# A change to a kernel

A Trainium2 kernel in raw Bass. Each change is traced through the code before it is run; then its result is given, and at the end why.

## The inputs

From the reference program:

~~~python
D_MODEL = 1024
BATCH = 1
SEQ = 512
DEPTH = 2
CTX_LEN = 256
GRID_W = 64
N_MIXERS = 2
N_CONV_LAYERS = (DEPTH + 1) // 2
N_RET_LAYERS = DEPTH // 2
CONV_WIDTH = 31
RET_HEADS = 4
RET_DK = D_MODEL // RET_HEADS
RET_DV = D_MODEL // RET_HEADS
RET_QK = RET_HEADS * RET_DK
RET_V = RET_HEADS * RET_DV
RET_IN = 2 * RET_QK + 3 * RET_V
RET_CHUNK = 128
FFN_DIM = ((8 * D_MODEL // 3 + 127) // 128) * 128
FFN_CONV_WIDTH = 3
ROPE_BASE = 10000.0
NORM_EPS = 1e-6
GN_EPS = 1e-5
kernel_name = "hybrid_conformer_retention_dit"
_drawn_inputs = setup_inputs
def setup_inputs(seed: int = 0) -> dict:
    key = jax.random.key(seed)
    ks = jax.random.split(key, 32)
    f32 = jnp.float32
    d, f = D_MODEL, FFN_DIM
    na, nb = N_CONV_LAYERS, N_RET_LAYERS
    def nrm(k, shape, scale):
        return jax.random.normal(k, shape, f32) * scale
    base_decay = jnp.asarray(np.log(-np.log(1.0 - 2.0 ** (-5.0 - np.arange(RET_HEADS)))), dtype=f32)
    return {
        "x": nrm(ks[0], (BATCH, SEQ, d), 1.0),
        "c": nrm(ks[1], (BATCH, d), 1.0),
        "ctx": nrm(ks[2], (BATCH, CTX_LEN, d), 1.0),
        "c_ctx": nrm(ks[3], (d,), 1.0),
        "ada_w": nrm(ks[4], (DEPTH, d, 6 * d), 0.5 * d ** -0.5),
        "ada_b": nrm(ks[5], (DEPTH, 6 * d), 0.01),
        "norm1_g": 1.0 + nrm(ks[6], (DEPTH, d), 0.02),
        "norm2_g": 1.0 + nrm(ks[7], (DEPTH, d), 0.02),
        "conv_pw1_w": nrm(ks[8], (na, d, 2 * d), d ** -0.5),
        "conv_pw1_b": nrm(ks[9], (na, 2 * d), 0.01),
        "conv_dw_w": nrm(ks[10], (na, CONV_WIDTH, d), CONV_WIDTH ** -0.5),
        "conv_dw_b": nrm(ks[11], (na, d), 0.01),
        "conv_ln_g": 1.0 + nrm(ks[12], (na, d), 0.02),
        "conv_ln_b": nrm(ks[13], (na, d), 0.01),
        "conv_pw2_w": nrm(ks[14], (na, d, d), d ** -0.5),
        "conv_pw2_b": nrm(ks[15], (na, d), 0.01),
        "ret_w_in": nrm(ks[16], (nb, d, RET_IN), d ** -0.5),
        "ret_w_out": nrm(ks[17], (nb, RET_V, d), RET_V ** -0.5),
        "ret_decay_f": base_decay[None, :] + nrm(ks[18], (nb, RET_HEADS), 0.01),
        "ret_decay_b": base_decay[None, :] + nrm(ks[19], (nb, RET_HEADS), 0.01),
        "ret_gn_f": 1.0 + nrm(ks[20], (nb, RET_V), 0.02),
        "ret_gn_b": 1.0 + nrm(ks[21], (nb, RET_V), 0.02),
        "ffn_w_in": nrm(ks[22], (DEPTH, d, 2 * f), d ** -0.5),
        "ffn_dw_w": nrm(ks[23], (DEPTH, FFN_CONV_WIDTH, f), FFN_CONV_WIDTH ** -0.5),
        "ffn_dw_b": nrm(ks[24], (DEPTH, f), 0.01),
        "ffn_w_out": nrm(ks[25], (DEPTH, f, d), f ** -0.5),
        "final_g": 1.0 + nrm(ks[26], (d,), 0.02),
    }
def setup_inputs(seed=0):
    import zlib
    import numpy as np
    out = dict(_drawn_inputs(seed))
    spreads = {}
    factors = {'ada_b': 2.978,
     'norm1_g': 5.068,
     'norm2_g': 6.264,
     'conv_pw1_b': 8.0,
     'conv_dw_b': 8.0,
     'conv_ln_g': 8.0,
     'conv_ln_b': 8.0,
     'conv_pw2_b': 8.0,
     'ret_gn_f': 8.0,
     'ret_gn_b': 8.0,
     'ffn_dw_b': 8.0,
     'final_g': 2.792}
    for name, (base, spread) in spreads.items():
        noise = np.random.default_rng([zlib.crc32(name.encode()), seed]).standard_normal(out[name].shape)
        drawn = base * np.exp(spread * noise) if base else spread * noise
        out[name] = __import__('jax').numpy.asarray(drawn.astype(out[name].dtype))
    for name, factor in factors.items():
        out[name] = (out[name] * factor).astype(out[name].dtype)
    return out
~~~

## The kernel

This version passes the check below. Parts that the changes do not touch are left out, as marked.

~~~python
from contextlib import ExitStack
import concourse.bass as bass
from concourse import mybir
F32 = mybir.dt.float32
F32R = mybir.dt.float32r
ALU = mybir.AluOpType
ACT = mybir.ActivationFunctionType
ds = bass.ds
P = 128
D = 1024
KT = D // P
LAT, CTX = 512, 256
TOK = LAT + CTX
LT, CT = LAT // P, CTX // P
PART = CTX
DEPTH = 2
F = ((8 * D // 3 + 127) // 128) * 128
FT = F // P
TAPS = 31
PAD = TAPS // 2
CTX_PAD = PAD + LAT + PAD + 1
CTX_OUT = CTX_PAD - PAD
OUTW = CTX_OUT + CTX
HALF = OUTW // 2
# ... lines 25 to 31 left out
CHUNKS = [FT - 16, 8, 8]
RING = 4
PW1, PW2 = 0, KT
FFN0 = PW2 + KT // 2
# ... lines 36 to 41 left out
NORM_PARTS = [0, 3, 3, 3, 2, 2]
PARTS_BEFORE = [sum(NORM_PARTS[:n]) for n in range(7)]
# ... lines 44 to 81 left out
FIRST_GROUPS = 4
# ... lines 83 to 85 left out
MOD_TILES = 48
MOD_BUFS = 2
MOD_JOBS = [(j, v) for j in range(2 * KT) for v in range(2)] + [(j, 0) for j in range(2 * KT, MOD_TILES)]
MOD_SLOTS = FT - 2
# ... lines 90 to 94 left out
def backbone(nc, x_cols, params, ada_groups, ada_cols, c_rows, w_units, decay_f, decay_b, gn_f, gn_b, eye, ages, tri_low, tri_up, rope_row, rope_col, token_cols, out_cols_major, out):
    with ExitStack() as stack:
# ... lines 97 to 108 left out
        rstd = sb("rstd", [P, TOK])
# ... lines 110 to 115 left out
        mean_of = sb("mean_of", [P, P])
# ... lines 117 to 127 left out
        with ExitStack() as ph:
            conv = sb("conv", [P, KT, OUTW], F32, ph)
# ... lines 130 to 133 left out
            prod = sb("prod", [P, PROD_RING, HALF + 1], F32, ph)
            odd_row = sb("odd_row", [P, 2, HALF + 1], F32, ph)
            even_diag = sb("even_diag", [P, PE_EVEN[1], P], F32, ph)
            tap_even = sb("tap_even", [P, 2, HALF + 1], F32, ph)
            tap_sum = sb("tap_sum", [P, 2, HALF], F32, ph)
# ... lines 139 to 141 left out
        with ExitStack() as ph:
# ... lines 143 to 145 left out
            mod_tile = sb("mod_tile", [P, MOD_BUFS, D], F32, ph)
# ... lines 147 to 171 left out
        def in_tiles(buf):
            return buf.rearrange("p f (a n) -> p (f a) n", n=CTX)
# ... lines 174 to 184 left out
        def conv_rows(b):
            return conv[:, b, :].rearrange("p (m f) -> p f m", f=2)
        def ada_row(m):
            if isinstance(m, int) and m < 4:
                return rstd[:, 0:GROUP * P]
# ... lines 190 to 197 left out
        cosd = rstd[:, 0:LAT]
# ... lines 199 to 215 left out
            return decay_rounded[:, at // 4, at % 4 * P:(at % 4 + 1) * P]
        otok = w_raw[:]
        out_rstd = tok_rstd[:, 0:2]
        tok_std_row = tok_st[:]
        ps = stack.enter_context(nc.psum_tensor("ps", [P, 8, 512], F32))
        tok_sums = ps[:, 5, 0:6]
        x_squares = conv[:, KT - 1, 0:TOK]
        rstd_rows = ps[:, 3:5, :].rearrange("p a b -> p (a b)")[:, 0:TOK]
        sum_acc, even_acc = ps[:, 3, 0:HALF], ps[:, 4, 0:HALF + 1]
        sum_part, odd_part = ps[:, 1, 0:HALF], ps[:, 5, 0:HALF]
        def diagonal(n):
            return conv[:, KT - 1, n * P:(n + 1) * P] if n < 6 else ada_row0[:, (n - 6) * P:(n - 5) * P]
        def odd_weight(j, b):
            col = DW_W + KT * (2 * j + 1) + b
            return par[:, col:col + 1]
        def even_weight(j, b):
            col = DW_W + KT * 2 * j + b
            return par[:, col:col + 1]
        def sum_weight(j, b):
# ... lines 235 to 239 left out
        unit_done = sem("unit_done")
        slot_read = [sem("slot_read0"), sem("slot_read1")]
# ... lines 242 to 282 left out
        conv_ready = sem("conv_ready")
# ... lines 284 to 288 left out
        mod_tile_in = [sem(f"mod_tile_in{n}") for n in range(MOD_BUFS)]
        mod_job = sem("mod_job")
# ... lines 291 to 296 left out
        h_lo_ready = sem("h_lo_ready")
        sig_ready = sem("sig_ready")
# ... lines 299 to 347 left out
        FIRST_CTX = [ps[:, 2, 0:CTX], ps[:, 6, 0:CTX]]
        def part(t):
            return slice(t * PART, (t + 1) * PART)
        def groups(both):
            return [(0, LATS), (1, CTXS)] if both else [(0, LATS)]
        def stat_bank(norm, t):
            bank = (1, 5, 1)[t] if norm < 2 else 6 + (PARTS_BEFORE[norm] + t) % 2
            return ps[:, bank, 0:PART]
# ... lines 356 to 362 left out
        def conv_part(j, t):
            return conv[:, j, t * PART:(t + 1) * PART] if t < 2 else conv[:, j, CTX_OUT:OUTW]
# ... lines 365 to 369 left out
        def xg(t, j):
            if t:
                return X[:, j, CTXS]
            return m32[:, j // 3, (j % 3) * PART:(j % 3 + 1) * PART] if j < 6 else sq[:, j - 6, CTXS]
        def last_slot(s, n):
            return ps[:, 3 * ((s + n) % 2) + min(n // 2, 2), 0:PART]
        def prods_of(b):
            return PRODS - (LAST_ODD if b == KT - 1 else 0)
        def add_at(b, n):
            return (PRODS - 1) * b + n - 1
        def squared(t, j):
            return prod[:, j % 4, 0:PART] if t and j >= 4 else norm_buf[j % 4][:, part(t)]
        def xn(j, cols=slice(0, TOK)):
# ... lines 383 to 388 stand in the diff
                .then_inc(ada_first_in[m], 16)
        def raw_loads(unit):
            return unit // RING + (0 if unit % RING < 2 else 1)
        @block.sync
        def _(sp):
            sp.dma_start(par[:], params).then_inc(par_in, 16)
            for n in range(KT // 2):
                sp.dma_start(X[:, 2 * n:2 * n + 2, :], x_cols[:, 2 * n:2 * n + 2, :]).then_inc(x_in[n], 16)
            sp.dma_start(ident[:], eye).then_inc(eye_in, 16)
            for dst, src in ((rrow[:], rope_row), (rcol[:], rope_col), (tcol[:], token_cols),
                             (decay_log[:, 0:HEADS], decay_f.to_broadcast([P, HEADS])),
                             (decay_log[:, HEADS:], decay_b.to_broadcast([P, HEADS]))):
                sp.dma_start(dst, src).then_inc(consts_in, 16)
            def load(unit, r, kt=KT):
                if isinstance(unit, int):
                    src = w_units[unit, :, 0:kt * P]
                else:
                    src = w_units[ds(unit, 1), :, 0:kt * P].rearrange("a p n -> p (a n)")
                if not (isinstance(unit, int) and unit < RING):
                    sp.wait_ge(lo_ready, unit - (RING - 1))
                sp.dma_start(w_raw[:, r, 0:kt * P], src).then_inc(raw_ready[r], 16)
            def load_range(first, n, kt=KT):
                with sp.Fori(0, n // 4) as i:
                    for u in range(4):
                        load(4 * i + (first + u), (first + u) % RING, kt)
            def load_ffn(first):
                for n in CHUNKS:
                    load_range(2 * first, 2 * n)
                    load_range(2 * first + 2 * n, KT, n)
                    first += n + 4
            def load_group(m):
                for half in range(2):
                    sp.wait_ge(ada_done, 2 * m - (1 if m > 5 else 3) + half)
                    sp.dma_start(ada[:, half], ada_groups[m, half].rearrange("p (k n) -> p k n", n=GROUP * P)) \
                        .then_inc(ada_in[half], 16)
            sp.wait_ge(ada_done, 6)
# ... lines 425 to 438 stand in the diff
                sp.wait_ge(out_scaled, j + 2)
                sp.dma_start(out_cols_major[:, j:j + 2, 0:PART], X[:, j:j + 2, 0:PART]).then_inc(stored, 16)
            for half in range(2):
                sp.wait_ge(out_by_act, half + 1)
                sp.dma_start(out[0:P, out_cols(half)], otok[:, 2, out_cols(half)]).then_inc(stored, 16)
                sp.wait_ge(out_by_dve, half + 1)
                sp.dma_start(out[P:PART, out_cols(half)], otok[:, 3, out_cols(half)]).then_inc(stored, 16)
            sp.wait_ge(stored, 16 * KT)
        @block.gpsimd
        def _(pool):
            nc.gpsimd.memset(mean_of[:], 1.0 / D).then_inc(filled, 1)
# ... lines 450 to 467 left out
            def add_products(b, ns):
                row = odd_row[:, b % 2, 0:HALF]
                for n in ns:
# ... lines 471 to 474 left out
                    nc.gpsimd.tensor_tensor(row, row, prod[:, at % PROD_RING, 0:HALF], ALU.add).then_inc(prod_added, 1)
            def finish_rows(b):
# ... lines 477 to 479 left out
                nc.gpsimd.tensor_tensor(conv_rows(b)[:, 0, :], tap_even[:, p, 0:HALF], odd_row[:, p, 0:HALF], ALU.add) \
                    .then_inc(row_step, 1)
                pool.wait_ge(row_step, 2 * b + 1)
                nc.gpsimd.tensor_tensor(odd_row[:, p, 0:HALF], odd_row[:, p, 0:HALF], tap_even[:, p, 1:HALF + 1], ALU.add) \
# ... lines 484 to 486 left out
                nc.gpsimd.tensor_tensor(conv_rows(b)[:, 1, :], tap_sum[:, p, :], odd_row[:, p, 0:HALF], ALU.subtract) \
                    .then_inc(conv_ready, 1)
# ... lines 489 to 498 left out
            pool.wait_ge(h_lo_ready, KT * (PARTS_BEFORE[1] + 1))
            pool.wait_ge(slot_read[1], S_LN // 2 + 1)
            for j in range(POOL_CENTERS):
                nc.gpsimd.tensor_tensor(conv_part(j, 2), conv_part(j, 2), rstd[:, part(2)], ALU.subtract) \
                    .then_inc(ctx_centered, 1)
            for j in range(KT):
                pool.wait_ge(ctx_centered, j + 1)
                square_centered(2, j)
# ... lines 507 to 516 stand in the diff
                    for dst, src in ((iota, ages), (tlow, tri_low), (tup, tri_up)):
                        pool.dma_start(dst[:], src).then_inc(ages_in, 16)
                else:
                    pool.wait_ge(y_step, 3 * h)
                for n, g in enumerate((gn_f, gn_b)):
                    pool.dma_start(gn_row[:, n, :], g[:, h * DH:(h + 1) * DH].to_broadcast([P, DH])) \
                        .then_inc(gn_in, 16)
            pool.wait_ge(rstd_ready, PARTS_BEFORE[5] + 1)
            pool.wait_ge(first_xg_ready, KT)
            for j in range(KT):
                nc.gpsimd.tensor_tensor(X[:, j, part(0)], xg(0, j), rstd[:, part(0)], ALU.mult).then_inc(out_scaled, 1)
        @block.tensor
        def _(pe):
            def mm(o, a, b, first, last):
                return nc.tensor.matmul(o, a, b, start=first, stop=last, skip_group_check=True)
# ... lines 532 to 537 left out
            def unit_product(unit, r, kt, src, streams, ready=None, done=unit_done, k0=0, k1=None, first_done=None):
                s_hi, s_lo = src
                pe.wait_ge(lo_ready, unit + 1)
                for n, (o, toks) in enumerate(streams):
                    for k in range(k0, kt if k1 is None else k1):
# ... lines 543 to 545 left out
                        for a, b in ((a_hi, s_hi), (a_hi, s_lo), (a_lo, s_hi)):
                            m = mm(o, a, b[:, k, toks], k == 0 and a is a_hi and b is s_hi, k == kt - 1 and a is a_lo)
# ... lines 548 to 552 left out
            def slot(p, bank):
                return ps[:, 3 * p + bank, :]
            def pair_block(blk, q, s, half, src, both, ready):
                slot_free(s, half)
                for h in range(2):
                    streams = [(slot(s % 2, h), LATS)]
                    if both:
                        streams.append((slot(s % 2, 2)[:, h * CTX:(h + 1) * CTX], CTXS))
                    unit_product(2 * blk + h, 2 * q + h, KT, src, streams, ready)
            def sum_squares(norm, t):
                g = PARTS_BEFORE[norm] + t
                pe.wait_ge(ssq_ready, add_count(norm, KT - 1, t))
                pe.wait_ge(std_ready, g - 1)
                mm(stat_bank(norm, t), mean_of[:], rstd[:, part(t)], True, True).then_inc(sq_summed, 1)
            def sum_tiles(norm, t, squared, n_at, steps, src):
                for n in range(steps):
                    pe.wait_ge(squared, n_at + n + 1)
                    tiles = src(n)
                    for a, tile in enumerate(tiles):
                        last = n == steps - 1 and a == len(tiles) - 1
                        m = mm(stat_bank(norm, t), mean_of[:], tile, n == 0 and a == 0, last)
# ... lines 574 to 581 left out
            def out_phase(blk, s, kt, src, both, ready):
                first_two(blk, s, kt, src, both, ready)
                for i in range(2):
                    for u in range(4):
# ... lines 586 to 588 left out
                        streams = [(slot((s + u) % 2, 0), LATS)] + \
                            ([(slot((s + u) % 2, 2)[:, 0:CTX], CTXS)] if both else [])
                        unit_product(2 * blk + 4 * i + u, u, kt, src, streams, ready)
            def part_slot_free(s, n):
                if n < 2:
                    slot_free(s + n, None)
                elif n >= 6:
                    pe.wait_ge(slot_read[(s + n) % 2], (s + n) // 2 - 2)
            def by_parts(unit, s, kt, src, parts, norm):
                for t in range(parts):
                    for i in range(4):
                        n = 4 * t + i
                        part_slot_free(s, n)
                        streams = [(slot((s + n) % 2, n // 2 % 3)[:, 0:PART], part(t))]
# ... lines 603 to 645 left out
            def last_out_phase(blk, s, kt, src, ready):
# ... lines 647 to 651 left out
                for t in range(2):
                    for i in range(4):
# ... lines 654 to 658 left out
                        unit_product(unit + i, i, kt, src, [(last_slot(s, n), part(t))], None, unit_done if t else part_done)
# ... lines 660 to 666 left out
                pe.wait_ge(std_ready, PARTS_BEFORE[5])
                token_sums(rstd, True)
# ... lines 669 to 672 left out
            def ada_products(m):
                if not isinstance(m, int) or m:
                    pe.wait_ge(ada_row_ready, m)
                first = isinstance(m, int) and m <= FIRST_GROUPS
                for half in range(2):
                    if first:
# ... lines 679 to 681 left out
                    w = ada_first[m][half] if first else ada[:, half]
                    for k in range(KT // 2):
                        o = mm(ps[32 * k:32 * k + 32, 6, :], silu_c[:, half * (KT // 2) + k, :], w[:, k, :],
# ... lines 685 to 693 left out
            def keep_busy(n):
                for _ in range(n):
                    mm(ps[:, 2, 0:P], mean_of[:], mean_of[:], True, True)
# ... lines 697 to 699 left out
            for t in range(6):
                m = mm(tok_sums[:, t:t + 1], x_squares[:, t * P:(t + 1) * P], mean_of[:, 0:1], True, True)
# ... lines 702 to 704 left out
            mm(ps[:, 3, :], mean_of[:], flat_sq[:, LATS], True, True)
            mm(ps[:, 4, 0:CTX], mean_of[:], flat_sq[:, CTXS], True, True).then_inc(rows_ready, 1)
# ... lines 707 to 711 left out
            def first_block(h, k0, k1):
                streams = [(slot(0, 1 - h), LATS), (ps[:, 2 if h else 5, 0:CTX], CTXS)]
# ... lines 714 to 731 left out
            def first_evens(n, made, b, at):
                pe.wait_ge(even_diag_ready, made)
                pe.wait_ge(slot_read[0], at)
                for j in range(n):
                    m = mm(even_acc, even_diag[:, j, :], even_in(b, j, HALF + 1), j == 0, j == n - 1)
                m.then_inc(even_seeded, 1)
            def pw1_body(i):
                for q in range(2):
# ... lines 740 to 742 left out
                    pe.wait_ge(sig_ready, b)
                    streams = [(slot(0, 1), LATS), (ps[:, 5, 0:CTX], CTXS)]
# ... lines 745 to 749 left out
                    unit_product(unit + 1, 2 * q + 1, KT, (H_hi, H_lo),
                                 [(slot(0, 0), LATS), (ps[:, 2, 0:CTX], CTXS)], first_done=value_lat_done)
# ... lines 752 to 759 left out
            def last_taps(b):
                pe.wait_ge(sig_ready, KT)
                pe.wait_ge(diagonals_ready, LAST_SUM + LAST_ODD)
                pe.wait_ge(both_ready, KT)
                for n in range(LAST_SUM):
                    mm(sum_part, diagonal(n), both_phases[:, n:n + HALF], n == 0, n == LAST_SUM - 1)
                for n in range(LAST_ODD):
# ... lines 767 to 773 stand in the diff
                if j == 1:
                    last_taps(KT - 1)
                    ada_transposes(8)
                if j == KT - 1:
# ... lines 778 to 784 stand in the diff
                for n in range(KT):
                    if t == 0:
                        pe.wait_ge(stat_sq, n + 1)
                    elif t == 1 and n >= POOL_SQUARES:
                        pe.wait_ge(stat_sq, KT + n - POOL_SQUARES + 1)
                    else:
                        pe.wait_ge(stat_sq_pool, (POOL_SQUARES if t == 2 else 0) + n + 1)
                    last = n == KT - 1
                    mm(stat_bank(1, t), mean_of[:], squared(t, n), n == 0, last).then_inc(sq_summed if last else stat_used, 1)
# ... lines 794 to 797 left out
            def by_rows(t, pair):
                for i in pair:
                    part_slot_free(S_PW2, 4 * t + i)
                for k in range(KT):
                    for i in pair:
                        n = 4 * t + i
                        unit_product(2 * PW2 + i, i, KT, src, [(slot(n % 2, n // 2 % 3)[:, 0:PART], part(t))],
                                     (h_lo_ready, KT * (PARTS_BEFORE[1] + t)),
                                     None if k < KT - 1 else unit_done if t == 2 else part_done, k, k + 1)
            for t in range(3):
                for i in range(4):
# ... lines 809 to 811 left out
                    elif i > 1:
                        part_slot_free(S_PW2, n)
                        unit_product(2 * PW2 + i, i, KT, src, [(slot(n % 2, n // 2 % 3)[:, 0:PART], part(t))],
# ... lines 815 to 822 left out
                    if n == 5:
                        for _ in range(8):
                            mm(ps[:, 6, 0:P], mean_of[:], mean_of[:], True, True)
            by_parts(2 * PW2 + FULL, S_PW2 + 12, KT, src, 3, 2)
            def ffn(blk, s, layer, both):
# ... lines 828 to 831 left out
                for q, t in order:
                    if t == 0:
                        slot_free(s + q, None)
                    if q == 0 and t == 0 and not both:
                        for k in range(KT):
                            for h in range(2):
                                unit_product(2 * blk + h, h, KT, H, [(slot(0, h)[:, part(0)], part(0))],
                                             (h_lo_ready, KT * PARTS_BEFORE[norm]), None, k, k + 1)
# ... lines 840 to 842 left out
                    for h in range(2):
                        o = slot(q, 2)[:, h * CTX:(h + 1) * CTX] if t == 2 else slot(q, h)[:, part(t)]
                        unit_product(2 * blk + 2 * q + h, 2 * q + h, KT, H, [(o, part(t))],
                                     (h_lo_ready, KT * (PARTS_BEFORE[norm] + t)) if q == 0 else None,
# ... lines 847 to 850 left out
                for c_no, n in enumerate(CHUNKS):
# ... lines 852 to 855 left out
                    if c_no < len(CHUNKS) - 1:
                        out_phase(blk, s, n, (mid_hi, mid_lo), both, (mid_lo_ready, mid_at))
                    elif layer == DEPTH - 1:
# ... lines 859 to 863 left out
            ffn(FFN0, S_FFN0, 0, True)
            H2 = (H_hi, H_lo)
            def token_major(blk, streams):
                u0 = 2 * blk % RING
                pe.wait_ge(lo_ready, 2 * blk + 2)
                for o, t0 in streams:
                    for k in range(KT):
                        b_hi, b_lo = (w[:, u0:u0 + 2, k * P:(k + 1) * P] for w in (w_hi, w_lo))
                        a_hi, a_lo = (a[:, k, t0:t0 + P] for a in H2)
                        mm(o, a_hi, b_hi, k == 0, False)
                        mm(o, a_hi, b_lo, False, False)
                        m = mm(o, a_lo, b_hi, False, k == KT - 1)
# ... lines 876 to 886 left out
            def context_state(h, s):
                slot_free(s + 3, None)
                pe.wait_ge(slot_read[0], (s + 2) // 2 + 1)
                for d in range(2):
                    for f in range(2):
                        for t in range(CT):
                            m = mm(ps[:, 3 + d, f * DH:(f + 1) * DH], kctx[:, d, t, f * P:(f + 1) * P], vctx[:, t, :],
# ... lines 894 to 896 left out
            for h in range(HEADS):
# ... lines 898 to 916 left out
                if h == 0:
                    pe.wait_ge(h_lo_ready, h_at + 3 * KT)
# ... lines 919 to 964 left out
        def _(act):
            A = nc.scalar.activation
            def split_hi(unit, r):
# ... lines 968 to 976 left out
                A(w_hi[:, r, :], w_raw[:, r, :], ACT.Copy).then_inc(hi_ready, 1)
            def split_hi_at(base, i, off):
# ... lines 979 to 983 left out
                A(w_hi[:, unit % RING, :], w_raw[:, unit % RING, :], ACT.Copy).then_inc(hi_ready, 1)
            def bank(p, b):
                return ps[:, 3 * p + b, :]
            def square(norm, u, w, t=None):
# ... lines 988 to 993 left out
                A((rstd if u == 0 else sq[:, u % 2])[:, cols], X[:, u, cols], ACT.Square).then_inc(sq_ready, 1)
            def root(norm, t):
                act.wait_ge(sq_summed, PARTS_BEFORE[norm] + t + 1)
                A(rstd[:, part(t)], stat_bank(norm, t), ACT.Sqrt, bias=eps[:, 0:1]).then_inc(std_ready, 1)
            def norm_hi(norm, t, tiles):
                n_at = KT * (PARTS_BEFORE[norm] + t)
                def hi(j):
                    b = norm_buf[j % 4][:, part(t)]
                    if norm == 1:
                        act.wait_ge(modulated, KT * t + j + 1)
                        A(H_hi[:, j, part(t)], b, ACT.Copy).then_inc(h_hi_ready, 1)
                    else:
                        A(H_hi[:, j, part(t)], b, ACT.Identity, bias=shift(norm, t, j)).then_inc(h_hi_ready, 1)
                for n, j in enumerate(tiles):
# ... lines 1008 to 1011 left out
                    b = norm_buf[j % 4][:, part(t)]
# ... lines 1013 to 1018 left out
            def ada_copy(m):
# ... lines 1020 to 1022 left out
                A(ada_row(m), ps[:, 6, :], ACT.Copy).then_inc(ada_row_ready, 1)
# ... lines 1024 to 1049 left out
            def products(b, ns):
                for n in ns:
                    frm = odd_in(b, n, HALF)
                    if n == 0:
                        A(odd_row[:, b % 2, 0:HALF], frm, ACT.Identity, scale=odd_weight(n, b),
# ... lines 1055 to 1059 left out
                    A(prod[:, at % PROD_RING, 0:HALF], frm, ACT.Copy, scale=odd_weight(n, b)).then_inc(prod_ready, 1)
            def even_diagonals(b):
                if b:
                    act.wait_ge(even_seeded, b)
                for n in range(PE_EVEN[b % 2]):
                    A(even_diag[:, n, :], ident[:], ACT.Copy, scale=even_weight(n, b)).then_inc(even_diag_ready, 1)
            def gates(b):
# ... lines 1067 to 1070 left out
                A(rstd[:, LATS], bank(0, 1), ACT.Sigmoid, bias=bias)
                A(rstd[:, CTXS], ps[:, 5, 0:CTX], ACT.Sigmoid, bias=bias).then_inc(sig_ready, 1)
# ... lines 1073 to 1076 left out
            for b in range(KT):
                if b == KT - 1:
                    for n in range(LAST_SUM + LAST_ODD):
                        w = sum_weight(n, b) if n < LAST_SUM else odd_weight(ODD_TAPS - LAST_ODD + n - LAST_SUM, b)
                        A(diagonal(n), ident[:], ACT.Copy, scale=w).then_inc(diagonals_ready, 1)
                split_hi(2 * b + 4, (2 * b + 4) % RING)
                act.wait_ge(slot_read[0], S_PW1 // 2 + b + 1)
                if b >= 2:
                    act.wait_ge(conv_ready, b - 1)
# ... lines 1086 to 1097 left out
            A(tok_std_row, eps[:, 0:1], ACT.Sqrt)
            def center_squares():
                for j in range(KT):
                    act.wait_ge(centered, j + 1)
                    if j >= 4:
                        act.wait_ge(stat_used, j - 3)
                    A(norm_buf[j % 4][:, part(0)], conv_part(j, 0), ACT.Square).then_inc(stat_sq, 1)
# ... lines 1105 to 1111 stand in the diff
                if j < KT - 1:
                    act.wait_ge(centered, KT + j + 1)
                else:
                    act.wait_ge(slot_read[0], S_LN // 2 + 1)
                A(squared(1, j), conv_part(j, 1), ACT.Square).then_inc(stat_sq, 1)
            root(1, 1)
            norm_hi(1, 0, range(KT))
            ada_copy(10)
            def gated(p, both, gates, bias=None, lat=None, ctx=None):
                for m, toks in groups(both):
                    if m == 0:
                        src = bank(p, 0) if lat is None else ps[:, lat, :]
                    else:
                        src = bank(p, 2)[:, 0:CTX] if ctx is None else ctx
# ... lines 1126 to 1128 left out
            def gated_part(p, b, t, gates, bias=None):
                A(tmp[:, p, part(t)], bank(p, b)[:, 0:PART], ACT.Identity, scale=gates[t // 2],
# ... lines 1131 to 1141 left out
            def by_parts(unit, first, s, x_at, e0, parts, layer, gate_at, norm, done_at, beside, bias=False):
                for t in range(parts):
                    for i in range(4):
                        u, n = first + i, 4 * t + i
# ... lines 1146 to 1162 left out
                        if t == parts - 1 and (i < 3 or first == 0):
                            split_hi(unit + 4 + i, i)
            def tail_steps(norm):
                def beside(t, i):
                    if t and i == 0:
                        root(norm, t - 1)
                    elif t and norm < 5:
# ... lines 1170 to 1190 left out
            def token_root():
                act.wait_ge(sq_summed, PARTS_BEFORE[5] + 2)
# ... lines 1193 to 1241 left out
            def ffn(blk, s, layer, both, x_at):
                f = 0
                for c_no, n in enumerate(CHUNKS):
                    act.wait_ge(x_updated, x_at)
                    def pairs(i):
                        for q in range(2):
# ... lines 1248 to 1262 left out
                            A(mid_hi[:, ds(2 * i + q, 1), 0:w], m32[:, q:q + 1, 0:w], ACT.Copy).then_inc(mid_hi_ready, 1)
# ... lines 1264 to 1288 left out
            def y_parts(h):
                act.wait_ge(yT_done, h + 1)
                for f in range(2):
                    A(y_hi[:, 2 * h + f, :], ps[:, 6 + f, :], ACT.Copy).then_inc(y_hi_ready, 1)
            for h in range(HEADS):
# ... lines 1294 to 1310 left out
                A(qs_hi, q32, ACT.Copy).then_inc(qk_hi_ready, 1)
                split_hi(u + 6, (u + 6) % RING)
                act.wait_ge(rot_step, 15 * h + 15)
                A(ks_hi, k32, ACT.Copy).then_inc(qk_hi_ready, 1)
                act.wait_ge(unit_done, 2 * (blk + 2) + 2)
                A(V_hi[:].rearrange("p a b -> p (a b)"), ps[:, 0:2, :].rearrange("p a b -> p (a b)"), ACT.Copy)
                A(vctx.rearrange("p a b -> p (a b)"), ps[:, 2, :], ACT.Copy).then_inc(slot_read[0], 1)
# ... lines 1318 to 1320 left out
                A(y_hi[:, last_y, :], ps[:, 3:5, :], ACT.Copy).then_inc(state_hi_ready, 1)
# ... lines 1322 to 1325 left out
                A(kq_hi[:], q_dec, ACT.Copy).then_inc(qd_hi_ready, 1)
                for d in range(2):
# ... lines 1328 to 1331 left out
                    A(b_hi, b, ACT.Copy).then_inc(scores_hi_ready, 1)
                for d in range(2):
# ... lines 1334 to 1346 left out
                    if d == 0:
                        act.wait_ge(score_done, 7 * h + 6)
                        act.wait_ge(qdec_ready, 2 * h + 2)
                        A(ks_hi, q32, ACT.Copy).then_inc(qd_hi_ready, 1)
# ... lines 1351 to 1354 left out
        def _(dve):
            v = nc.vector
            def bank(p, b):
                return ps[:, 3 * p + b, :]
# ... lines 1359 to 1364 left out
            def recip(norm, t):
                g = PARTS_BEFORE[norm] + t
                dve.wait_ge(std_ready, g + 1)
                v.reciprocal(rstd[:, part(t)], rstd[:, part(t)]).then_inc(rstd_ready, 1)
                dve.wait_ge(rstd_ready, g + 1)
            def add_squares(norm, u, w, t=None):
# ... lines 1371 to 1375 left out
                v.tensor_tensor(rstd[:, cols], rstd[:, cols], sq[:, u % 2, cols], ALU.add).then_inc(ssq_ready, 1)
            def norm_scale(norm, t, tiles):
                for j in tiles:
                    b = norm_buf[j % 4][:, part(t)]
                    if j >= 4:
                        dve.wait_ge(h_lo_ready, KT * (PARTS_BEFORE[norm] + t) + j - 3)
# ... lines 1382 to 1388 left out
            def norm_lo(norm, t, tiles):
                for j in tiles:
                    dve.wait_ge(h_hi_ready, KT * (PARTS_BEFORE[norm] + t) + j + 1)
# ... lines 1392 to 1396 left out
                    o.then_inc(h_lo_ready, 1)
# ... lines 1398 to 1410 left out
            def modulation(m, layer, t0, t1, at):
                if layer == 0:
                    dve.wait_ge(mod_sum, m + 1)
                else:
                    dve.wait_ge(mod_job, m)
# ... lines 1416 to 1500 left out
            def sum_tap(b, j):
# ... lines 1502 to 1513 left out
                else:
                    if b >= 2:
                        dve.wait_ge(conv_ready, b - 1)
# ... lines 1517 to 1519 left out
            def even_tap(b, j):
# ... lines 1521 to 1529 left out
                else:
                    if b >= 2:
                        dve.wait_ge(conv_ready, b - 1)
# ... lines 1533 to 1535 left out
            def last_block(b):
                made = steps_made[0]
                at = {}
                def sum_step(j):
# ... lines 1540 to 1544 left out
                    else:
# ... lines 1546 to 1549 left out
                        else:
                            w = par[:, DW_W + KT * 2 * j + b:DW_W + KT * 2 * j + b + 1]
                            dve.wait_ge(conv_ready, b - 1)
# ... lines 1553 to 1583 left out
            for b in range(KT):
                dve.wait_ge(sig_ready, b + 1)
# ... lines 1586 to 1620 left out
            def last_rows(b):
# ... lines 1622 to 1624 left out
                v.tensor_tensor(tap_sum[:, p, :], tap_sum[:, p, :], sum_part, ALU.add).then_inc(last_row, 1)
                dve.wait_ge(prod_added, (PRODS - 1) * KT - LAST_ODD)
                v.tensor_tensor(row, row, odd_part, ALU.add).then_inc(last_row, 1)
                dve.wait_ge(last_row, 2)
                v.tensor_tensor(conv_rows(b)[:, 0, :], even[:, 0:HALF], row, ALU.add).then_inc(last_row, 1)
                dve.wait_ge(last_row, 3)
                v.tensor_tensor(row, row, even[:, 1:HALF + 1], ALU.add).then_inc(last_row, 1)
                dve.wait_ge(last_row, 4)
                v.tensor_tensor(conv_rows(b)[:, 1, :], tap_sum[:, p, :], row, ALU.subtract).then_inc(conv_ready, 1)
# ... lines 1634 to 1665 left out
            def residual_part(s, x_at, e, u, t):
                p = (s + e) % 2
                dve.wait_ge(slot_read[p], (s + e) // 2 + 1)
                v.tensor_tensor(X[:, u, part(t)], X[:, u, part(t)], tmp[:, p, part(t)], ALU.add).then_inc(x_updated, 1)
# ... lines 1670 to 1675 left out
            def by_parts(unit, first, s, x_at, e0, parts, norm, before, after):
                for t in range(parts):
                    for i in range(4):
                        u, e = first + i, e0 + 4 * t + i
# ... lines 1680 to 1690 left out
                        if t == parts - 1 and (i < 2 or first == 0):
                            split_lo(unit + 4 + i, i)
                if first:
# ... lines 1694 to 1707 left out
            def scaled_by_g(x_count, j, t):
                dve.wait_ge(x_updated, x_count)
                v.tensor_scalar(xg(t, j), X[:, j, part(t)], par[:, FINAL_G + j:FINAL_G + j + 1], None, ALU.mult) \
                    .then_inc(xg_ready if t else first_xg_ready, 1)
            def last_out_phase(blk, s, x_at):
# ... lines 1713 to 1721 left out
                for t in range(2):
                    for i in range(4):
# ... lines 1724 to 1728 left out
                        if t and i == 3:
                            dve.wait_ge(unit_done, 2 * blk + KT)
                            v.scalar_tensor_tensor(X[:, u, part(t)], last_slot(s + FULL, 4 * t + i), mod[:, 1, 40 + u, 0:1],
                                                   X[:, u, part(t)], ALU.mult, ALU.add).then_inc(x_updated, 1)
# ... lines 1733 to 1761 left out
            def ln_after(t, i):
                if t < 2:
                    norm_lo(1, t + 1, LN_TILES[i])
                if (t, i) == (0, 2):
                    dve.wait_ge(slot_read[1], S_LN // 2 + 1)
                    dve.wait_ge(ctx_centered, POOL_CENTERS)
                    for j in range(POOL_CENTERS, KT):
                        v.tensor_tensor(conv_part(j, 2), conv_part(j, 2), rstd[:, part(2)], ALU.subtract) \
# ... lines 1770 to 1774 left out
                    ada_sum(11, 0, 11)
                    modulation(11, 0, 40, 48, 12)
            by_parts(2 * PW2, 0, S_PW2, 0, 0, 3, 2, ln_before, ln_after)
            dve.wait_ge(mod_ready, 13)
            by_parts(2 * PW2 + FULL, FULL, S_PW2, 0, 3 * FULL, 3, 2, tail_before(2), tail_after(2))
            split_lo(2 * PW2 + 11, 3)
# ... lines 1781 to 1788 stand in the diff
                    buf = mod_tile[:, n % MOD_BUFS, :]
                    dve.wait_ge(silu_rows_ready, 2)
                    dve.wait_ge(mod_tile_in[n % MOD_BUFS], 16 * (n // MOD_BUFS + 1))
                    v.tensor_tensor_reduce(buf, buf, silu_rows[c], 1.0, 0.0, ALU.mult, ALU.add,
                                           accum_out=mod[:, 1, j, c:c + 1]).then_inc(mod_job, 1)
            def ffn(blk, s, layer, both, x_at):
# ... lines 1795 to 1799 left out
                for c_no, n in enumerate(CHUNKS):
                    def pairs(i):
                        for q in range(2):
# ... lines 1803 to 1811 left out
                            streams = [(bank(q, 1), 0, LAT)] + ([(bank(q, 2)[:, CTX:], LAT, CTX)] if both else [])
# ... lines 1813 to 1815 left out
                            for n_s, (b, t0, m) in enumerate(streams):
# ... lines 1817 to 1820 left out
                            o = v.tensor_tensor(m32[:, q, LATS], bank(q, 0), tmp[:, q, LATS], ALU.mult)
                            if both:
                                o = v.tensor_tensor(m32[:, q, CTXS], bank(q, 2)[:, 0:CTX], tmp[:, q, CTXS], ALU.mult)
# ... lines 1824 to 1840 left out
                    if c_no < len(CHUNKS) - 1:
                        out_phase(blk, s, x_at, both)
                    elif layer == DEPTH - 1:
                        last_out_phase(blk, s, x_at)
                    else:
                        modulation(len(MOD_JOBS), 1, 0, 48, 13)
# ... lines 1847 to 1849 left out
            ffn(FFN0, S_FFN0, 0, True, X_FFN0)
# ... lines 1851 to 1855 left out
            def rotate(p, dst, scale, n, frees=None):
                for f in range(2):
# ... lines 1858 to 1864 left out
                    src = bank(p, f)
# ... lines 1866 to 1875 left out
                    halves = (a.rearrange("p (a n) -> p a n", n=CTX) for a in (cosd, rot))
# ... lines 1877 to 2003 left out
def laid_out(inputs):
# ... lines 2005 to 2019 left out
    first = w[0][:, 0:2 * D].reshape(D, 2, FIRST_GROUPS, 2 * P).transpose(0, 2, 1, 3).reshape(D, 2 * D)
# ... lines 2021 to 2046 left out
def weight_units(inputs):
# ... lines 2048 to 2060 left out
        for part in range(5):
            for u in range(2):
                put(2 * (RET + 5 * h + part) + u, ret_in, part * D + h * DH + u * P)
    for layer, first in enumerate((FFN0, FFN1)):
        w_in, w_out = (np.asarray(inputs[n])[layer] for n in ("ffn_w_in", "ffn_w_out"))
        f = 0
        for n in CHUNKS:
# ... lines 2068 to 2072 left out
            first, f = first + n + 4, f + n
    return units
def kernel(**inputs):
# ... lines 2076 to 2088 left out
    first = r.results[0]["out_cols"].transpose(2, 1, 0).reshape(PART, D)
    return _np.concatenate([first, r.results[0]["out_rows"]])[None]
~~~

## The check

Each version is built for the chip and then run in the instruction-level simulator with its race detector on. The run must end, and the outputs must be finite and agree with the reference within bounds. A version can fail by a data race, a semaphore race, a deadlock, NaN or inf, wrong values, a read of memory that it has not written, or a refusal by the build. The simulator fills memory that was never written with NaN and refuses most reads of bytes that still belong to an earlier tile.

## Change 1, to the kernel above

~~~diff
--- before.py
+++ after.py
@@ -383,6 +383,8 @@
             return conv[:, j, cols]
         def x_square(k):
             return conv[:, k, 0:TOK] if k < KT - 1 else norm_buf[0]
+        def jobs_done(slot):
+            return min(len(MOD_JOBS), len(MOD_JOBS) * slot // MOD_SLOTS)
         block = stack.enter_context(nc.Block())
         def load_first(eng, m, half):
             eng.dma_start(ada_first[m][half], ada_groups[m, half].rearrange("p (k n) -> p k n", n=GROUP * P)) \
@@ -425,14 +427,33 @@
             load(2, 2)
             load(3, 3)
             for b in range(KT + 2):
+                if b == KT + 1:
+                    load_group(11)
                 load(2 * b + 4, (2 * b + 4) % RING)
                 load(2 * b + 5, (2 * b + 5) % RING)
                 if b < 6:
                     if b % 2 == 0:
                         load_group(b // 2 + 5)
-                else:
+                elif b <= KT:
                     load_group(b + 2)
-            load_ffn(FFN0)
+            def load_tile(n):
+                if n >= MOD_BUFS:
+                    sp.wait_ge(mod_job, n - MOD_BUFS + 1)
+                sp.dma_start(mod_tile[:, n % MOD_BUFS, :], ada_cols[MOD_JOBS[n][0]]).then_inc(mod_tile_in[n % MOD_BUFS], 16)
+            def load_first_ffn():
+                first, slot, tile = 2 * FFN0, 0, 0
+                for n in CHUNKS:
+                    for u in range(2 * n + KT):
+                        load(first + u, (first + u) % RING, KT if u < 2 * n else n)
+                        if u >= KT and u % 2 == 0 and u < KT + 2 * n:
+                            if slot == 0:
+                                sp.wait_ge(h_lo_ready, KT * PARTS_BEFORE[3])
+                            while tile < min(len(MOD_JOBS), jobs_done(slot) + MOD_BUFS):
+                                load_tile(tile)
+                                tile += 1
+                            slot += 1
+                    first += 2 * n + KT
+            load_first_ffn()
             load_range(2 * RET, 2 * (FFN1 - RET))
             load_ffn(FFN1)
             for j in range(0, KT, 2):
@@ -507,10 +528,6 @@
             pool.wait_ge(h_lo_ready, KT * PARTS_BEFORE[3])
             for v in range(2):
                 pool.dma_start(silu_rows[v], c_rows[v:v + 1, :].to_broadcast([P, D])).then_inc(c_rows_in, 16)
-            for n, (j, _) in enumerate(MOD_JOBS):
-                if n >= MOD_BUFS:
-                    pool.wait_ge(mod_job, n - MOD_BUFS + 1)
-                pool.dma_start(mod_tile[:, n % MOD_BUFS, :], ada_cols[j]).then_inc(mod_tile_in[n % MOD_BUFS], 16)
             for h in range(HEADS):
                 if h == 0:
                     pool.wait_ge(h_lo_ready, KT * PARTS_BEFORE[4])
@@ -767,7 +784,12 @@
                     m = mm(odd_part, diagonal(LAST_SUM + n), odd_in(b, ODD_TAPS - LAST_ODD + n, HALF), n == 0,
                            n == LAST_ODD - 1)
                 m.then_inc(parts_ready, 1)
+            def mean_ctx(j):
+                pe.wait_ge(conv_ready, j + 1)
+                return mm(ps[:, 2, CTX:2 * CTX], mean_of[:], conv[:, j, CTX_OUT:OUTW], j == 0, j == KT - 1)
             ada_products(8)
+            for j in range(KT - 2):
+                mean_ctx(j)
             first_evens(PE_EVEN[1], 7 * (KT // 2), 1, S_PW1 // 2 + KT)
             slot_free(S_LN, None)
             for j in range(KT):
@@ -778,7 +800,8 @@
                     ada_products(9)
                 pe.wait_ge(conv_ready, j + 1)
                 mm(slot(0, 0), mean_of[:], conv[:, j, 0:LAT], j == 0, j == KT - 1)
-                m = mm(slot(0, 2)[:, 0:CTX], mean_of[:], conv[:, j, CTX_OUT:OUTW], j == 0, j == KT - 1)
+                if j >= KT - 2:
+                    m = mean_ctx(j)
             m.then_inc(mu_summed, 1)
             ada_transposes(9)
             def variance(t):
@@ -1105,7 +1128,7 @@
             ada_copy(9)
             act.wait_ge(prod_ready, PRODS * KT - LAST_ODD)
             act.wait_ge(mu_summed, 1)
-            A(rstd[:, part(2)], bank(0, 2)[:, 0:PART], ACT.Copy).then_inc(slot_read[1], 1)
+            A(rstd[:, part(2)], bank(0, 2)[:, CTX:2 * CTX], ACT.Copy).then_inc(slot_read[1], 1)
             center_squares()
             root(1, 0)
             for j in range(POOL_SQUARES, KT):
@@ -1781,8 +1804,7 @@
             recip(2, 2)
             normed(2, 2)
             def mod_jobs(slot, early):
-                first = len(MOD_JOBS) * (slot - 1) // MOD_SLOTS
-                end = min(len(MOD_JOBS), len(MOD_JOBS) * slot // MOD_SLOTS)
+                first, end = jobs_done(slot - 1), jobs_done(slot)
                 cut = max(first, end - MOD_BUFS)
                 for n in range(first, cut) if early else range(cut, end):
                     j, c = MOD_JOBS[n]
~~~

### Trace

**Step 1. Hunks in order.**
1. `jobs_done(slot)` is added at kernel scope, from `MOD_JOBS` and `MOD_SLOTS`.
2. SP: `load_group(11)` moves ahead of units 22 and 23. `load_first_ffn` replaces `load_ffn(FFN0)` and interleaves DMAs into `mod_tile`, using `mod_job`, `mod_tile_in` and `h_lo_ready`.
3. Pool: the `mod_tile` loop is removed.
4. PE: `mean_ctx(j)` writes `ps[:, 2, CTX:2*CTX]`. Six calls come before `first_evens`.
5. PE: the remaining two calls stay in the j loop.
6. ACT: the context mean is read from columns CTX:2*CTX of bank 2.
7. DVE: `first` and `end` are taken from `jobs_done`.

**Step 2. `jobs_done`.** MOD_JOBS has 2·16 + 32 = 64 entries. FT = 22, so MOD_SLOTS = 20. jobs_done(0..3) = 0, 3, 6, 9, then 12, 16; jobs_done(19) = 60 and jobs_done(20) = 64. The old DVE expressions give the same numbers. The definition stands before the engine blocks, so SP and DVE both see it.

**Step 3. `load_group(11)`.** It waits `ada_done` at 21 and 22, which are the two halves of group 10. Could group 10's product need unit 22 or 23, now queued behind this wait? ACT runs `ada_copy(10)` right after `norm_hi(1, 0, ...)`, before its PW2 parts, and that copy reads the product of group 10. Units 22 and 23 belong to `by_parts(2 * PW2 + FULL, ...)`, the later PW2 section. Units 20 and 21 are already issued at b = 8. The PE line with group 10's product is left out, but ACT's order places it early. The overwrite of `ada` keeps its `ada_done` waits. No cycle shows.

**Step 4. Weight units in `load_first_ffn`.** CHUNKS = [6, 8, 8]. Chunk 0 loads 2·6 + 8 = 20 units from 24, the first 12 with kt = 8 and the last 8 with kt = 6. The old `load_range` calls did the same: 2·first, 2·n, then KT units with n. `first` grows by 2n + 8, twice n + 4. The integer branch gives `w_units[unit, :, 0:kt*P]`, whose shape fits `w_raw[:, r, 0:kt*P]`. Each load keeps `lo_ready >= unit - 3`. The order agrees.

**Step 5. Tile DMAs: slot ownership.** Tile n ≥ 2 waits `mod_job >= n - 1`, so job n - 2, the last reader of that buffer, is complete. Tiles 0 and 1 come after `h_lo_ready >= KT * PARTS_BEFORE[3]` = 48, the threshold Pool used. `mod_tile` lies in the second phase and may cover `conv` or `prod`. Pool's squares in `prod` feed PE through `stat_sq_pool`, then the variance, the norm and PW2, all before norm 2 reaches 48. This is an order by semaphores, not by Pool's queue, so changing the issuing engine does not lose it. The two buffers have separate semaphores with at most one DMA in flight each, as the Trainium skill asks in its DMA page. DVE waits 16·(n//2 + 1), which only tile n can complete.

**Step 6. Can SP and DVE lock?** Within a chunk, slot k falls at u = 8 + 2k (locally). Chunk 0 has slots 0..5, chunk 1 has 6..13, chunk 2 has 14..21.
First: slot 0, after unit 8, loads tiles 0 and 1 with no `mod_job` wait.
Slot 1, after unit 10: target 3 + 2 = 5, so tiles 2, 3, 4 with `mod_job` 1, 2, 3. DVE slot 1 has jobs 0..2: early job 0, late jobs 1 and 2. Job 0 frees tile 2, job 1 frees tile 3, job 2 frees tile 4.
Middle: slot 5 has jobs 12..15. Early jobs 12 and 13 use tiles loaded at slot 4 (target 14). SP then loads 14 and 15 after them, and late jobs follow.
Last: slot 20 has target min(64, 66) = 64, tiles 62 and 63, waiting `mod_job` 61 and 62. Slot 21 loads none.
The late jobs of slot s need SP past unit 8 + 2s, which waits for the low split of local unit 4 + 2s. That split belongs to pair s, whose ring places it replaces. It is safe if DVE runs late slot s after that split. The calls of `mod_jobs` are left out; the early/late cut at MOD_BUFS matches this loading exactly. SP has issued eight units ahead, so the waits for `mod_job` do not starve pair s.

**Step 7. Pool after removal.** Pool goes on to `h_lo_ready >= KT * PARTS_BEFORE[4]` = 72, the norm of the next layer, before it loads `iota` and the rest. DVE reaches that norm only after this FFN's work. The `silu_rows` DMAs and their wait remain.

**Step 8. `mean_ctx` inputs and deadlock.** Calls j = 0..5 wait `conv_ready` 1..6. Pool increments it on the second row's write, after waiting for the first row through `row_step`, so both interleaved rows are written. `conv_ready` 6 needs blocks 0..5 only, whose even seeds PE already made. The seed for block 7 is later in PE's queue, and DVE's last block itself waits `conv_ready, b - 1` = 6. No cycle.

**Step 9. The accumulation group.** j = 0 starts and clears bank 2's bits. Before j = 6 and 7, PE writes bank 4 (`even_acc`), bank 0, banks 1 and 5 (`last_taps`) and bank 6 (ada products). The transposes' destination is left out, yet the old group in bank 2 also spanned `ada_transposes(8)`. The PW1 value group in columns 0:CTX is finished, and clearing bits leaves its data. `mu_summed` hangs on call 7, the last matmul. ACT reads the same 256 columns, fp32, and increments `slot_read[1]` on that read.

**Step 10. Bank 2 against block 7's value.** PW1's last value product stands in `ps[:, 2, 0:CTX]`, read by DVE before `slot_read[0]` reaches S_PW1//2 + 8. `mean_ctx(0)` now precedes both `first_evens`' wait for that value and `slot_free(S_LN, None)`. Columns are disjoint, but the Trainium skill's PSUM page says a TensorE write and a VectorE read in one bank and quadrant collide even at disjoint columns. `conv_ready` 1..6 does not order it. The remaining guard is `ada_products(8)`, which waits `ada_row_ready >= 8`, that is `ada_copy(7)`. In iteration b = 7 ACT waits `slot_read[0], S_PW1 // 2 + b + 1` = S_PW1//2 + 8 and then goes into lines left out. If the copy stands there, the read is ordered before `mean_ctx(0)`; if it stands in an earlier iteration, it is not. The printed lines do not settle this.

**Step 11. Weighing.** SP's tile schedule, the group's bits and the inputs all close. The riskiest access is the early write to bank 2; the line that would close it is `pe.wait_ge(ada_row_ready, m)` with m = 8, fed by an ACT copy after block 7's `slot_read` wait. No printed line shows a certain fault. The forecast is a pass, with a bank conflict as the main alternative and a lock over tiles behind it.

Verdict before the run: it passes the check (chance of passing: 62 in 100).

### Result

The version failed with a data race.

~~~text
PsumBankConflict: PSUM bank conflict (core 0): DVE READ(ps) and the earlier PE WRITE(ps) both use PSUM bank 2, partitions 0-31, and nothing orders them: the earlier instruction is PE instruction #984 and engine DVE is only synchronized with PE instructions through #966.
Prior Instruction I-2114 :  PE Matmult wait:S[conv_ready]>=6 out=[dt.float32@ps_set+1280:[[4096, 128], [1, 256]]] in=[dt.float32@conv_set+4448:[[6272, 128], [1, 256]], dt.float32@mean_of_set:[[128, 128], [1, 128]]] start_tensor_calc=False stop_tensor_calc=False tile_size=(128, 128) tile_position=(0, 0) 
Current Instruction I-12897 : DVE TensorScalarPtr wait:S[unit_done]>=16 out=[dt.float32@sq_set+271:[[1536, 128], [1, 128], [409, 2]]] in=[dt.float32@ps_set+1024:[[4096, 128], [1, 256]], dt.float32@par_set+135:[[768, 128], [1, 1]], dt.float32@rstd_set+512:[[768, 128], [1, 256]]] op0=AluOpType.add reverse0=False op1=AluOpType.mult reverse1=False apply_transpose=False is_tensor_scalar_addr=False is_scalar_tensor_tensor=True is_tensor_tensor_scan=False negate_second_output=False  update:S[slot_read0]++1
~~~

## Trying a fix

Step 10 found it: #984, waiting `conv_ready` >= 6 at `ps` offset 1280, is `mean_ctx(5)`; DVE I-12897, at 1024 after `unit_done` >= 16, reads block 7's value. A repair needs `slot_read[0]` at S_PW1//2 + 8 before `mean_ctx(0)`; `first_evens` already waits it.

~~~diff
--- before.py
+++ after.py
@@ -789,7 +789,7 @@
                 return mm(ps[:, 2, CTX:2 * CTX], mean_of[:], conv[:, j, CTX_OUT:OUTW], j == 0, j == KT - 1)
             ada_products(8)
+            first_evens(PE_EVEN[1], 7 * (KT // 2), 1, S_PW1 // 2 + KT)
             for j in range(KT - 2):
                 mean_ctx(j)
-            first_evens(PE_EVEN[1], 7 * (KT // 2), 1, S_PW1 // 2 + KT)
             slot_free(S_LN, None)
             for j in range(KT):
~~~

The conflicting DVE read itself increments `slot_read0`, and `first_evens` waits for block 7's count before its matmuls. All six early calls then follow that read in PE's queue. The seed for block 7 no longer waits for `conv_ready`, and blocks 0 to 5 need nothing later from PE, so no new lock appears. The remaining risk is a second fault in SP's tile schedule or the moved `load_group(11)`, which the first failure may have hidden. Chance of passing: 77 in 100.

The patched version passed the check.

The pass confirms that `first_evens`' existing `slot_read[0]` wait covers the six early writes, with no lock or further fault in the check; the patched version was not run on a chip. It cures the fault and adds no wait. It gives up the chance for those six matmuls to run before or beside block 7's context read; they still stand ahead of `slot_free(S_LN, None)`. The forecast's claim that blocks 0 to 5 need nothing later from PE rests partly on left-out lines. No run tested SP's tile schedule or `load_group(11)` alone.

## Why change 1 failed

The Trainium skill's PSUM page decides the case: a TensorE write and a VectorE read in one bank and quadrant collide, disjoint columns included. By that page a chip overlapping them raises `PSUM_COLLISION` and can return wrong data; not run.

Before the change, both the wait in `first_evens` and `slot_free(S_LN, None)` stood ahead of the whole context group in PE's queue.

The trace in hindsight. Step 10 reached the exact pair, then left it to `ada_products(8)` and an ACT copy whose place was not known; step 11 named `pe.wait_ge(ada_row_ready, m)` as the closing line without showing that it covers block 7's DVE read. The failing run shows that it does not. The printed evidence was one-sided: the visible PE wait for that read, in `first_evens`, stood after the six writes, and SP loads group 7 as early as b = 4, which hints at an early `ada_copy(7)`.

Step 6 also miscounts. At slot 5 the target is 18, so tiles 14 to 17 load, not only 14 and 15. The lock it left open did not occur in the patched version, which keeps that SP code.

To carry over. When matmuls are moved ahead of a wait, list every ScalarE or VectorE access, read or write, to the target PSUM bank in the quadrants written that this wait ordered, disjoint columns included, and treat each as unordered until another semaphore wait, or a chain of them, is shown to order it.
